# A change to a kernel

A Trainium2 kernel in raw Bass. Each change is traced through the code before it is run; then its result is given, and at the end why.

## The inputs

From the reference program:

~~~python
D_MODEL = 1024
BATCH = 1
SEQ = 1024
DEPTH = 2
HEAD_DIM = 64
BRANCH_WIDTH = D_MODEL
A_Q_HEADS = BRANCH_WIDTH // HEAD_DIM
A_KV_HEADS = 2
A_WINDOW = 128
B_Q_HEADS = BRANCH_WIDTH // HEAD_DIM
B_KV_HEADS = 4
B_PAIRS = ((128, 1), (512, 4), (2048, 16))
N_GROUPS = len(B_PAIRS)
BLOCK = 128
ROT_DIM = HEAD_DIM // 4
ROPE_THETA = 500000.0
EPS = 1e-6
N_MIXERS = 2
N_A = (DEPTH + 1) // 2
N_B = DEPTH // 2
A_COLS = (A_Q_HEADS + 2 * A_KV_HEADS) * HEAD_DIM + BRANCH_WIDTH
B_GROUP_COLS = (B_Q_HEADS + 2 * B_KV_HEADS) * HEAD_DIM
B_COLS = N_GROUPS * B_GROUP_COLS + BRANCH_WIDTH
SCALE = HEAD_DIM ** -0.5
GRID_W = 64
CTX_LEN = 256
N_HEADS = 8
KV_HEADS = 2
GROUP = N_HEADS // KV_HEADS
HEAD_DIM_2 = D_MODEL // N_HEADS
Q_DIM = N_HEADS * HEAD_DIM_2
KV_DIM = KV_HEADS * HEAD_DIM_2
AXIS_DIM = HEAD_DIM_2 // 2
AXIS_PAIRS = AXIS_DIM // 2
ROPE_THETA_2 = 10000.0
Q_BLOCK = 128
ATTN_SCALE = 1.0 / math.sqrt(HEAD_DIM_2)
POOL_WINDOWS = (2, 4, 8, 16)
D_FF = 2816
CONV_W = 3
def setup_inputs(seed=0):
    out = dict(first_inputs(seed))
    for name, value in second_inputs(seed + 1).items():
        if name != "x":
            out[name + "_2"] = value
    return out
def setup_inputs(seed=0):
    import zlib
    import numpy as np
    out = dict(_drawn_inputs(seed))
    spreads = {}
    factors = {'norm_a': 8.0,
     'q_gain_a': 8.0,
     'k_gain_a': 8.0,
     'sinks_a': 8.0,
     'norm_b': 8.0,
     'q_gain_b': 8.0,
     'k_gain_b': 8.0,
     'g_pre_mix_2': 30.28,
     'g_post_ffn_2': 23.6,
     'g_q_2': 64.0,
     'g_k_2': 64.0,
     'b_pool_2': 200.0,
     'pool_scale_2': 200.0,
     'conv_b_2': 200.0,
     'c_2': 2.736,
     'ctx_2': 8.0,
     'c_ctx_2': 8.0,
     'b_mod_2': 8.0,
     'g_post_mix_2': 50.023,
     'g_pre_ffn_2': 8.0,
     'w_qkv_2': 8.0,
     'w_o_2': 8.0,
     'w_pool_2': 8.0,
     'w_up_2': 2.721,
     'conv_w_2': 2.99,
     'w_down_2': 2.721}
    for name, (base, spread) in spreads.items():
        noise = np.random.default_rng([zlib.crc32(name.encode()), seed]).standard_normal(out[name].shape)
        drawn = base * np.exp(spread * noise) if base else spread * noise
        out[name] = __import__('jax').numpy.asarray(drawn.astype(out[name].dtype))
    for name, factor in factors.items():
        out[name] = (out[name] * factor).astype(out[name].dtype)
    return out
~~~

## The kernel

This version passes the check below. Parts that the changes do not touch are left out, as marked.

~~~python
from contextlib import ExitStack
import numpy as np
import concourse.bass as bass
from concourse import mybir
F32 = mybir.dt.float32
F32R = mybir.dt.float32r
ALU = mybir.AluOpType
ACT = mybir.ActivationFunctionType
AX_X = mybir.AxisListType.X
P = 128
D = 1024
KT = D // P
# ... lines 13 to 29 left out
class Count:
    made = []
    def __init__(self, nc, ctx, name):
        self.sem, self.base = ctx.enter_context(nc.semaphore(name)), 0
        Count.made.append(self)
    def at(self, n):
        return self.base + n
    def passed(self, n):
        self.base += n
class Core:
    def __init__(self, nc, ctx):
# ... lines 41 to 51 left out
        self.acc_used_act = Count(nc, ctx, "acc_used_act")
# ... lines 53 to 57 left out
        self.turned_used = Count(nc, ctx, "turned_used")
# ... lines 59 to 73 left out
        self.heads_out = Count(nc, ctx, "heads_out")
        self.kq_hi = Count(nc, ctx, "kq_hi")
        self.kq_rows = Count(nc, ctx, "kq_rows")
        self.kq_turned = Count(nc, ctx, "kq_turned")
        self.kq_out_dve = Count(nc, ctx, "kq_out_dve")
        self.kq_out_act = Count(nc, ctx, "kq_out_act")
        self.values = Count(nc, ctx, "values")
# ... lines 81 to 199 left out
    def __init__(self, core, st, w, chunk0=0, at=None):
        self.core, self.w, self.chunk0, self.cw = core, w, chunk0, w.shape[3]
# ... lines 202 to 216 left out
        core, KH = self.core, KT // self.HALVES
# ... lines 218 to 231 left out
        core = self.core
# ... lines 233 to 243 left out
def mixer_out(core, T, unsplit, old, weights, X, modulation, context):
    nc, (t_hi, t_lo), ps = core.nc, T, core.ps
# ... lines 246 to 248 left out
    with ExitStack() as st:
        modulation.buffers(st)
        assert nc.sbuf_base <= context.at
        with nc.Block() as block:
# ... lines 253 to 331 left out
            def _(pe):
# ... lines 333 to 336 left out
                for c in range(CHUNKS):
                    for k in range(KT):
# ... lines 339 to 346 left out
                        if c and k == 0:
                            pe.wait_ge(core.acc_used_dve.sem, core.acc_used_dve.at(TILES // 2))
                            for t in range(CTX_TILES):
                                context.turn(pe, t, ps[:, 2 * t:2 * t + 2, :])
# ... lines 351 to 376 left out
    at = (i % 4) * 2 * P + i // 4
# ... lines 378 to 380 left out
        self.core, self.source = core, source
    def buffers(self, st, tiles):
        core = self.core
# ... lines 384 to 392 left out
        core = self.core
# ... lines 394 to 398 left out
        core, ss, rs = self.core, self.ss[:, s:s + 1], self.rs[:, s:s + 1]
# ... lines 400 to 410 left out
        core = self.core
# ... lines 412 to 416 left out
        core = self.core
# ... lines 418 to 420 left out
def turn(core, tiles, stage, T=None, scale=None, shift=None, plain=None, ahead=None, kept=None):
    nc = core.nc
    pairs = tiles // 2
    with ExitStack() as st:
# ... lines 425 to 427 left out
        with nc.Block() as block:
            def ready(eng, m):
                if shift is not None:
                    eng.wait_ge(core.shifted.sem, core.shifted.at(m + 1))
                else:
                    eng.wait_ge(core.turned_used.sem, core.turned_used.at(2 * m + 6))
# ... lines 434 to 447 left out
            def _(pool):
                stage.pool_start(pool)
                with pool.Fori(0, pairs) as i:
                    for s in range(2):
                        stage.pool(pool, i, s, 2 * i + s)
                    for s in range(2):
                        m = 2 * i + s
                        if shift is not None:
                            pool.wait_ge(core.turned_used.sem, core.turned_used.at(2 * m + 6))
# ... lines 457 to 463 left out
            def _(dve):
                dve.nop().then_inc(core.turned_used.sem, 4)
                dve.nop().then_inc(core.staged.sem, 2)
                with dve.Fori(0, pairs) as i:
                    stage.prepare(dve, i)
                    for s in range(2):
                        m = 2 * i + s
                        dve.wait_ge(core.turned_used.sem, core.turned_used.at(2 * m + 2))
                        stage.dve(dve, i, s, m, rows[:, s]).then_inc(core.staged.sem, 1)
                    for s in range(2):
                        m = 2 * i + s
                        for b in range(2):
# ... lines 476 to 478 left out
                            if scale is None:
                                ins = dve.tensor_copy(dst, src)
                            else:
                                ins = dve.tensor_tensor(dst, src, bcast(scale[:, 4 * b:4 * b + 4], P), ALU.mult)
                            ins.then_inc(core.turned_used.sem, 1)
# ... lines 484 to 492 left out
            def _(pe):
                with pe.Fori(0, pairs) as i:
                    for s in range(2):
                        m = 2 * i + s
                        pe.wait_ge(core.staged.sem, core.staged.at(m + 3))
                        for b in range(2):
                            pe.wait_ge(core.turned_used.sem, core.turned_used.at(2 * m + b + 1))
# ... lines 500 to 516 left out
    core.turned_used.passed(2 * tiles + 4)
# ... lines 518 to 539 left out
class Group:
    def __init__(self, dilation, first, prev, gain, rotary, masks, drams, result=None, earlier=None, gate=None, sink=None, row_factors=None):
# ... lines 542 to 545 left out
        self.dilation, self.first, self.final = dilation, first, result is None
        self.result, self.earlier, self.gate = (None if rows is None else self.by_tiles(rows) for rows in (result, earlier, gate))
# ... lines 548 to 562 left out
class FirstUnit:
    def __init__(self, core, w, raw, units):
        self.core, self.w, self.raw = core, w, raw
# ... lines 566 to 569 left out
        core = self.core
        act.wait_ge(core.unit_raw.sem, core.unit_raw.at(16))
        for k in range(KT):
            act.activation(self.hi[:, k], self.raw[:, k], ACT.Copy).then_inc(core.unit_high.sem, 1)
    def low(self, dve):
        core = self.core
        for k in range(KT):
            dve.wait_ge(core.unit_high.sem, core.unit_high.at(k + 1))
            dve.tensor_tensor(self.lo[:, k], self.raw[:, k], self.hi[:, k].bitcast(F32), ALU.subtract)
    def passed(self):
        self.core.unit_raw.passed(16)
# ... lines 581 to 588 stand in the diff
    EACH = UNITS * TILES
    CONSTANTS = 16 * (2 * NG + len(masks))
    MERGED = EACH if NG > 1 else ITEMS
# ... lines 592 to 597 stand in the diff
        pairs_of_units, rest = divmod(i, 2 * TILES)
        return each * i - of_keys * (pairs_of_units * TILES + max(rest - TILES, 0))
    stored = (core.stored0, core.stored1, core.stored2, core.stored3)
    early = (core.early0, core.early1, core.early2, core.early3)
    gates = (core.gates0, core.gates1)
    with ExitStack() as st:
        raw, w_both = unit_tiles
        w_hi, w_lo = w_both[:, :, 0], w_both[:, :, 1]
        z = core.sb(st, "z", [P, 4, UCOLS])
# ... lines 607 to 612 left out
        vs = core.sb(st, "v_tiles", [P, TILES, HD])
        qT = core.sb(st, "qT", [P, 2, P])
        kT = core.sb(st, "kT", [P, TILES if SHARED else 2, P])
        pr = core.sb(st, "masked_then_probs", [P, 2, QUAD, 2, P])
        pT = core.sb(st, "probsT", [P, 2, QUAD, 2, P])
        U = core.sb(st, "unit_rows", [P, 4, 1 if SHARED else 2, UOUT])
        G = core.sb(st, "gate_rows", [P, 2, QUAD * HD])
        least = core.sb(st, "least_of_both", [P, 2, QUAD])
        wts = core.sb(st, "weights_of_both", [P, 2, 2, QUAD])
        wsum = core.sb(st, "weighted_sums", [P, 2, 2, QUAD])
        extra = core.sb(st, "sink_term", [P, 4, 2, QUAD])
        FILLING = 6
        def z_bank(i):
            return core.ps[:, 7 if isinstance(i, int) and i < FILLING and i % 2 else 0, 0:UCOLS]
        s_bank = core.ps[:, 1:3, :].rearrange("p b (h c k) -> p h b c k", h=2, c=2)
        qbank = core.ps[:, 3, 0:2 * P].rearrange("p (x t) -> p x t", t=P)
        kbank = core.ps[:, 4, 0:P]
        def s_of(h):
            return s_bank[:, h // 2, h % 2]
        o_bank = core.ps[:, 7, 0:QUAD * HD]
        y_bank = core.ps[:, 4, 2 * P:4 * P].rearrange("p (x t) -> p x t", t=P)
        o_columns = core.ps[:, 7, 0:2 * P].rearrange("p (x t) -> p x t", t=P)
        def by_head(rows):
# ... lines 636 to 638 left out
        class At:
            def __init__(self, i, t, group, unit):
# ... lines 641 to 644 left out
                self.here, self.key = (1, t) if SHARED else (self.par, self.par)
                self.heads, self.cols = (QUAD + 1, UCOLS) if self.own_keys else (QUAD, QUAD * HD)
                self.slots = (0, 1) if self.prev else (self.here,)
            def keys(self, rows):
                if not SHARED:
                    return kT[rows] if self.prev else kT[rows, self.par]
                return kT[rows, self.t - 1:self.t + 1] if self.prev else kT[rows, self.t]
        def walk(eng, step):
            def unit(i0, u, cur, before, more):
                for t in range(TILES if cur else DEPTH_):
                    i = i0 + t
                    def at(stage, t=t, i=i):
                        lag = LAG[stage]
                        if isinstance(i, int) and not 0 <= i - lag < ITEMS:
                            return None
                        group = cur if t >= lag else before
                        if group is None:
                            return None
                        return At(i - lag, (t - lag) % TILES, group, u if t >= lag else u - 1)
                    step(eng, at, t, i, u, more)
            before = None
            for n in range(UNITS if SHARED else 0):
                unit(n * TILES, n, groups[0], before, n < UNITS - 1)
                before = groups[0]
            for n, group in enumerate(() if SHARED else groups):
# ... lines 670 to 690 left out
        with nc.Block() as block:
            @block.sync
            def _(sp):
                KH = KT // 2
                def load(u, h):
                    cols = slice(0, UCOLS if not SHARED or u % 2 == 0 else QUAD * HD)
                    sp.dma_start(raw[:, h * KH:(h + 1) * KH, cols], w[u, :, h * KH:(h + 1) * KH, cols]).then_inc((core.raw0, core.raw1)[h].sem, 16)
                def step(sp, at, t, i, u, more):
# ... lines 699 to 702 left out
                    if t in (0, KH) and more:
# ... lines 704 to 707 left out
                        elif has_two_more(u, more):
                            sp.wait_ge(core.split.sem, core.split.at(i + KT))
                            load(u + 2, 0)
                    a = at("fold")
                    if a and not a.g.final:
# ... lines 713 to 718 left out
                    a = at("turn")
# ... lines 720 to 726 left out
                    a = at("turn_probs")
                    if a and a.g.final:
                        if not (isinstance(a.i, int) and a.i - 2 < FINAL):
                            sp.wait_ge(core.gated.sem, core.gated.at(a.i - 2 - FINAL + 1))
# ... lines 731 to 741 left out
                for s in stored:
                    sp.wait_ge(s.sem, s.at(16 * FINAL // 4 + 16))
            @block.gpsimd
            def _(pool):
                def split(u, k):
                    cols = slice(0, UCOLS if not SHARED or u % 2 == 0 else QUAD * HD)
# ... lines 748 to 752 left out
                def step(pool, at, t, i, u, more):
# ... lines 754 to 762 left out
                    elif ahead and isinstance(u, int) and u == NG * UNITS - 1 and 3 <= t < 3 + ahead.RING:
                        ahead.split(pool, 0, t - 3, 16 * NG * UNITS, ITEMS - KT)
                    a = at("out")
                    if a and SHARED:
# ... lines 767 to 771 left out
                    a = at("fold")
                    if a and a.g.final and not SHARED:
                        rows = U[:, a.q, 0, 0:QUAD * HD]
                        pool.wait_ge(gates[a.par].sem, gates[a.par].at(8 * (a.i - a.par) - 8 * FINAL + 16))
# ... lines 776 to 782 left out
                    a = at("scale")
# ... lines 784 to 797 left out
                    a = at("square")
                    if a:
# ... lines 800 to 803 left out
                        if a.own_keys:
                            pool.tensor_copy(vs[:, a.t], z[:, a.q, QK:UCOLS]).then_inc(core.values.sem, 1)
# ... lines 806 to 825 left out
            def _(pe):
                def project_part(a, t, ks):
                    for k in ks:
# ... lines 829 to 833 left out
                        if k == 0:
                            other = isinstance(a.i, int) and 1 <= a.i < FILLING
# ... lines 836 to 843 left out
                def score(a):
# ... lines 845 to 848 left out
                        rows = slice(h % 2 * HD, h % 2 * HD + HD)
                        out = s_of(h) if a.prev else s_of(h)[:, a.here]
                        last = nc.tensor.matmul(out, qT[rows, h // 2], a.keys(rows), start=True, stop=True)
                    last.then_inc(core.scores.sem, 1)
                def turn(a):
                    pe.wait_ge(core.rot_pool.sem, core.rot_pool.at(2 * a.i + 2))
                    for x in range(2):
                        last = nc.tensor.transpose(qbank[:, x], z[:, a.q, x * P:(x + 1) * P], core.ident[:])
                    last.then_inc(core.kq_turned.sem, 1)
# ... lines 858 to 865 stand in the diff
                    filling = isinstance(i, int) and i in (LAG["turn"], LAG["score"])
                    a, b, p = at("score"), at("turn"), at("project")
                    if a and not filling:
                        score(a)
                    if b and not filling:
                        turn(b)
                    if p:
                        project_part(p, t, range(0, KT // 2))
                    if a and filling:
                        score(a)
                        turn(b)
                    a = at("turn_probs")
# ... lines 878 to 888 left out
                    if filling and i == LAG["turn"]:
                        turn(b)
                    a = at("out")
                    if a:
                        if SHARED:
                            newest = min(a.i + LAG["out"] - LAG["turn"], ITEMS - 1)
                            pe.wait_ge(core.gated.sem, core.gated.at(a.i + 1))
                            pe.wait_ge(core.turned_used.sem, core.turned_used.at(a.i + 1))
# ... lines 897 to 900 left out
                        pe.wait_ge(core.values.sem, core.values.at(made(1, a.i + 1)))
# ... lines 902 to 904 left out
                        if SHARED:
# ... lines 906 to 911 left out
                        for h in range(0 if SHARED else QUAD):
# ... lines 913 to 918 left out
                        if not SHARED:
                            last.then_inc(core.pv.sem, 1)
                    a = at("fold")
                    if a and a.g.final and not SHARED:
                        pe.wait_ge(core.gated.sem, core.gated.at(a.i - FINAL + 1))
                        pe.wait_ge(core.turned_used.sem, core.turned_used.at(a.i - FINAL + 1))
                        newest = a.i + LAG["fold"] - LAG["turn"]
# ... lines 926 to 932 left out
            def _(act):
                act.nop().then_inc(core.acc_used_act.sem, 1)
                act.nop().then_inc(core.probs_t_act.sem, 1)
                act.nop().then_inc(core.turned_used.sem, 1)
                act.activation(extra[:, 0, 1], core.ones[:, 0:QUAD], ACT.Exp)
                def step(act, at, t, i, u, more):
                    a = at("fold")
                    if a and SHARED:
                        act.wait_ge(core.turned.sem, core.turned.at(a.i + 1))
                        act.activation(a.g.columns(columns, a.unit, a.t), y_bank, ACT.Copy).then_inc(core.turned_used.sem, 1)
                    a = at("turn")
# ... lines 944 to 948 left out
                    a = at("scale")
                    if a:
# ... lines 951 to 953 left out
                        for h in range(a.heads):
                            act.activation(scaled[:, h * HD:(h + 1) * HD], z[:, a.q, h * HD:(h + 1) * HD], ACT.Copy,
                                           scale=rs[:, a.par, h:h + 1]).then_inc(core.normed.sem, 1)
                    a = at("square")
# ... lines 958 to 962 left out
                    a = at("score")
                    if a:
                        if sinks:
                            act.wait_ge(core.mins.sem, core.mins.at(a.i + 1))
                        for h in range(QUAD):
# ... lines 968 to 973 left out
                            act.activation(x, x, ACT.Exp, bias=own, scale=-1.0, accum_out=total).then_inc(core.probs.sem, 1)
                        if sinks:
                            act.activation(extra[:, a.q, 1], extra[:, a.q, 0], ACT.Exp).then_inc(core.expo.sem, 1)
                    a = at("turn_probs")
# ... lines 978 to 986 left out
                    a = at("project")
                    if a:
# ... lines 989 to 992 left out
                        act.activation(z[:, a.q, 0:a.cols], z_bank(a.i)[:, 0:a.cols], ACT.Copy, scale=factor).then_inc(core.acc_used_act.sem, 1)
                    a = at("fold")
                    if a and a.g.final and not SHARED:
                        act.wait_ge(core.turned.sem, core.turned.at(a.i - FINAL + 1))
                        act.activation(a.g.columns(columns, a.unit - a.g.first, a.t), y_bank, ACT.Copy).then_inc(core.turned_used.sem, 1)
# ... lines 998 to 1006 left out
            def _(dve):
# ... lines 1008 to 1021 left out
                def step(dve, at, t, i, u, more):
                    a = at("fold")
# ... lines 1024 to 1029 left out
                    a = at("score")
                    if a:
                        dve.wait_ge(core.scores.sem, core.scores.at(a.i + 1))
                        if not (isinstance(a.i, int) and a.i < 4):
                            if isinstance(a.i, int) and a.i < FINAL + 4 or not a.g.final:
                                dve.wait_ge(stored[a.q].sem, stored[a.q].at(4 * (a.i - a.q) + 16))
                            else:
                                dve.wait_ge(core.turned.sem, core.turned.at(a.i - 4 - FINAL + 1))
                        dve.wait_ge(core.probs_t.sem, core.probs_t.at(2 * a.i + 2))
                        dve.nop(nofuse=True)
                        for h in range(QUAD):
# ... lines 1041 to 1045 left out
                            dve.tensor_tensor_reduce(out=out, in0=src, in1=mask, scale=1.0, scalar=INF, op0=ALU.add, op1=ALU.min,
# ... lines 1047 to 1055 left out
                    a = at("fold")
                    if a and SHARED:
                        dve.wait_ge(core.pv.sem, core.pv.at(a.i + 1 + 2))
                        dve.wait_ge(core.turned_used.sem, core.turned_used.at(a.i + 1 + 1))
                        rows = a.g.columns(columns, a.unit, a.t)
                        dve.tensor_tensor(rows, o_columns, rows, ALU.mult).then_inc(core.heads_out.sem, 1)
                    a = at("turn")
# ... lines 1063 to 1067 left out
                    a = at("scale")
                    if a:
                        zz, tt = z[:, a.q].rearrange("p (h d) -> p h d", d=HD), scaled[:].rearrange("p (h d) -> p h d", d=HD)
                        dve.wait_ge(core.normed.sem, core.normed.at(made(QUAD + 1, a.i + 1)))
                        dve.wait_ge(core.values.sem, core.values.at(made(1, a.i + 1)))
# ... lines 1073 to 1077 left out
                    a = at("square")
# ... lines 1079 to 1082 left out
                    a = at("turn_probs")
# ... lines 1084 to 1109 left out
                    if a and not SHARED:
                        own, total = U[:, a.q, 0, QUAD * HD:QUAD * HD + QUAD], U[:, a.q, 0, QUAD * HD + QUAD:UOUT]
                        if a.g.earlier is not None:
# ... lines 1113 to 1117 left out
                            if a.g.final:
                                dve.tensor_tensor(wsum[:, a.par, 0], wsum[:, a.par, 0], wsum[:, a.par, 1], ALU.add).then_inc(core.mins.sem, 1)
                                dve.wait_ge(core.mins.sem, core.mins.at(2 * (a.i - FINAL) + 1))
                                dve.reciprocal(wsum[:, a.par, 0], wsum[:, a.par, 0]).then_inc(core.mins.sem, 1)
                                dve.wait_ge(core.mins.sem, core.mins.at(2 * (a.i - FINAL) + 2))
# ... lines 1123 to 1130 left out
                        if a.g.final or a.g.earlier is not None:
# ... lines 1132 to 1142 left out
    for c, each in ((core.normed, QUAD + 1), (core.staged, 2), (core.kq_hi, 1), (core.kq_turned, 2), (core.values, 1)):
        c.passed(made(each, n))
    for s, e in zip(stored, early):
        s.passed(4 * FINAL + 16)
# ... lines 1147 to 1151 left out
    core.turned_used.passed(EACH + 1)
# ... lines 1153 to 1169 left out
def latent_attention(core, q, columns, first, rotary, kT_hi, kT_lo, v, v_low, ahead, first_columns, columns_of_first_head):
# ... lines 1171 to 1180 left out
    with ExitStack() as st:
# ... lines 1182 to 1196 left out
        with nc.Block() as block:
# ... lines 1198 to 1222 left out
            def _(pe):
# ... lines 1224 to 1249 left out
                def turn_probs(pe, n, h, factors_of):
# ... lines 1251 to 1274 left out
                def tile(pe, t, first, more):
                    for h in range(QH2):
                        n, p, j = t * QH2 + h, pair_of(t, h), earlier(t, h)[1]
                        some = not (first and h < 2)
                        turn_probs(pe, n, h, p if some and h % 2 == 0 else None)
# ... lines 1280 to 1301 left out
            def _(pool):
# ... lines 1303 to 1335 left out
                def tile(pool, t, first, more):
                    for h in range(QH2):
# ... lines 1338 to 1346 left out
                        elif not more:
# ... lines 1348 to 1353 left out
            def _(act):
# ... lines 1355 to 1357 left out
                def exps(act, n, h):
                    act.wait_ge(core.mins.sem, core.mins.at(n + 1))
                    b, q4 = h % 2, h % 4
                    act.activation(pr[:, b], s_bank(b)[:, 0:KEYS], ACT.Exp, bias=nb[:, b:b + 1], scale=SCALE,
# ... lines 1362 to 1476 left out
        self.core = core
# ... lines 1478 to 1499 left out
class FeedForward:
# ... lines 1501 to 1504 left out
    def __init__(self, core, combined, base, x_at, y, w_up, w_down, conv, hidden_dram, tail):
        self.core, self.combined, self.y, self.w_up, self.w_down = core, combined, y, w_up, w_down
# ... lines 1507 to 1515 left out
        self.val = place("values", [P, PAIRS, 2, P], F32, x_at + RKB)
# ... lines 1517 to 1536 left out
    def final(self, f):
        return isinstance(f, int) and f == FT - 1
    def slot(self, h, f, s):
        return 2 if h == 1 and self.final(f) else s
# ... lines 1541 to 1546 left out
    def sync(self, sp):
        core, combined, cv, stored, final = self.core, self.combined, self.cv, self.stored, self.final
        def step(sp, f, s):
            if not final(f):
# ... lines 1551 to 1569 left out
        def down(h, f, s):
            if h == 0 and isinstance(f, int) and f == FT - 2:
                sp.wait_ge(core.stored0.sem, core.stored0.at(8 * FT))
            if h == 0 and final(f):
# ... lines 1574 to 1587 left out
        core = self.core
# ... lines 1589 to 1594 left out
        core = self.core
# ... lines 1596 to 1602 left out
        core = self.core
# ... lines 1604 to 1608 left out
    def gpsimd(self, pool):
        core = self.core
        pool.wait_ge(core.x_kept.sem, core.x_kept.at(0))
        pool.nop(nofuse=True)
        def step(pool, f, s):
            if not self.final(f):
# ... lines 1615 to 1621 left out
        core = self.core
# ... lines 1623 to 1630 left out
        core = self.core
# ... lines 1632 to 1640 left out
        core = self.core
# ... lines 1642 to 1645 left out
    def scalar(self, act):
        core, gate, val, cv, bank, final, high = self.core, self.gate, self.val, self.cv, self.bank, self.final, self.high
        conv, stored, downs = self.conv, self.stored, self.downs
        def split(h, f, s):
# ... lines 1650 to 1654 left out
            elif to < 2:
# ... lines 1656 to 1658 left out
        def step(act, f, s):
# ... lines 1660 to 1663 left out
            if not final(f):
# ... lines 1665 to 1671 left out
            if not final(f):
# ... lines 1673 to 1682 left out
            act.activation(cv[:, s], gate[:].rearrange("p j h t -> p (j h t)"), ACT.Identity, scale=conv[:, 1, bass.ds(f, 1)],
                           bias=conv[:, 3, bass.ds(f, 1)]).then_inc(core.gate_mid.sem, 1)
            if final(f):
# ... lines 1686 to 1689 left out
        def down(h, f, s):
            if h == 0 and isinstance(f, int) and f == 0:
                return
            if not final(f):
                split(h, f + 1, 1 - s)
            elif h == 0:
# ... lines 1696 to 1709 left out
        core = self.core
# ... lines 1711 to 1715 left out
        core = self.core
# ... lines 1717 to 1729 left out
    def vector(self, dve):
        core, gate, val, cv, bank, final = self.core, self.gate, self.val, self.cv, self.bank, self.final
# ... lines 1732 to 1745 left out
        def step(dve, f, s):
            if isinstance(f, int) and f == 0:
                self.weight_sums(dve, 1, between=lambda: gate_odd(dve, 0, 0))
            else:
                if not final(f):
                    self.weight_sums(dve, f + 1)
                gate_odd(dve, f, s)
            if final(f):
# ... lines 1754 to 1767 left out
            if final(f):
# ... lines 1769 to 1775 left out
            if not final(f):
# ... lines 1777 to 1782 left out
        def down(h, f, s):
            if h == 0 and isinstance(f, int) and f == 0:
                return
            if not final(f):
                split(h, f + 1, 1 - s)
            elif h == 0:
# ... lines 1789 to 1812 left out
        core = self.core
# ... lines 1814 to 1816 left out
    def tensor(self, pe):
        core, nc, final = self.core, self.core.nc, self.final
        h_hi, h_lo, down_hi, down_lo = self.h_hi, self.h_lo, self.down_hi, self.down_lo
        def first_step(pe):
            for n in self.FIRST_ORDER:
                if n == 0:
                    pe.wait_ge(core.n_low.sem, core.n_low.at(-1))
                elif n == 1:
                    pe.wait_ge(core.combined_low_dve.sem, core.combined_low_dve.at(0))
                elif n == 2:
                    pe.wait_ge(core.combined_low.sem, core.combined_low.at(0))
                elif n == 3:
                    pe.wait_ge(core.parts_act.sem, core.parts_act.at(1))
                elif n == 4:
                    pe.wait_ge(core.parts_dve.sem, core.parts_dve.at(1))
                elif n == 5:
# ... lines 1833 to 1836 left out
        def step(pe, f, s):
            if isinstance(f, int) and f == 0:
                return first_step(pe)
            for n, (w, z, b, start, part) in enumerate(self.ORDER):
# ... lines 1841 to 1843 left out
                elif start:
                    need(pe, core.parts_dve, 5 * f - 10 + (2, 3, 5)[b - 1])
                elif b == 1:
# ... lines 1847 to 1851 left out
        for h in range(2):
            def down(pe, f, s):
                begin, end = isinstance(f, int) and f == 0, final(f)
# ... lines 1855 to 1875 left out
        core = self.core
# ... lines 1877 to 1884 left out
        self.core, self.w = core, w
        core.n += 1
        at = core.nc.alloc_sbuf_tensor_at
# ... lines 1888 to 1900 left out
        core, n = self.core, c * KT + k
# ... lines 1902 to 1912 left out
class OutProjection:
    SLOTS = TILES + 2
    SPLIT_EARLY = KT // 2
    def __init__(self, core, base, X, kept, factor_row, scale, shift, weights, ahead):
        self.core, self.X, self.kept, self.weights, self.combined = core, X, kept, weights, ahead.combined
        self.factor_row, self.scale, self.shift, self.ahead = factor_row, scale, shift, ahead
        at, K = core.nc.alloc_sbuf_tensor_at, RKB // 4
# ... lines 1920 to 1943 left out
        core = self.core
# ... lines 1945 to 1948 left out
        core, weights = self.core, self.weights
# ... lines 1950 to 1972 left out
        core, rs, weights = self.core, self.rs, self.weights
# ... lines 1974 to 1991 left out
    def scalar(self, act):
        core, X, T, ps = self.core, self.X, self.T, self.core.ps
# ... lines 1994 to 1999 left out
        def square(src, junk, out, done, at):
# ... lines 2001 to 2005 left out
        def first_half(m):
            act.wait_ge(core.acc.sem, core.acc.at(m + 1))
            square(ps[:, m, :], self.nrows[:, 0, 0:512], self.ss[:, 0, m:m + 1], core.x_squared, m + 1)
        def second_half(m):
            self.projected(act, m)
            square(ps[:, m % 2, :], ps[:, 6, :], self.ss[:, 1, m:m + 1], core.y_squared, m + 1)
            act.activation(self.rs[:, 0, m:m + 1], self.ss[:, 1, m:m + 1], ACT.Identity, scale=1.0 / D, bias=self.ss[:, 0, m:m + 1])\
               .then_inc(core.y_mean.sem, 1)
        def new_rows(m):
            act.wait_ge(core.x_new.sem, core.x_new.at(m + 1))
            square(X[:, m], ps[:, 6:8, :].rearrange("p b n -> p (b n)"), self.ss[:, 2, m:m + 1], core.n_squared, m + 1)
            act.activation(self.rs[:, 1, m:m + 1], self.ss[:, 2, m:m + 1], ACT.Identity, scale=1.0 / D, bias=core.eps[:]).then_inc(core.n_mean.sem, 1)
        def normed_rows(m):
            act.wait_ge(core.n_rstd.sem, core.n_rstd.at(m + 1))
            need(act, core.n_turned, m - 1)
            act.activation(self.nrows[:, m % 2], X[:, m], ACT.Copy, scale=self.rs[:, 1, m:m + 1]).then_inc(core.n_rows.sem, 1)
        def normed_columns(m):
            act.wait_ge(core.n_turned.sem, core.n_turned.at(m + 1))
            for k in range(4):
                act.activation(self.own(m // 2)[2 * (m % 2)][:, k * P:(k + 1) * P], ps[:, self.turn_bank(m), k * P:(k + 1) * P], ACT.Identity,
                               scale=self.scale[:, k:k + 1], bias=self.shift[:, k:k + 1]).then_inc(core.n_columns.sem, 1)
        def high(m):
# ... lines 2028 to 2032 left out
            elif m >= 4:
# ... lines 2034 to 2051 left out
        act.activation(self.ss[:, 0], self.ss[:, 0], ACT.Identity, scale=1.0 / D, bias=core.eps[:]).then_inc(core.x_mean.sem, 1)
# ... lines 2053 to 2077 left out
    def vector(self, dve):
        core, X, T, rs, ps = self.core, self.X, self.T, self.rs, self.core.ps
# ... lines 2080 to 2090 left out
        def normed_columns(m):
            dve.wait_ge(core.n_turned.sem, core.n_turned.at(m + 1))
            for k in range(4):
                dve.tensor_scalar(self.own(m // 2)[2 * (m % 2) + 1][:, k * P:(k + 1) * P], ps[:, self.turn_bank(m) + 1, k * P:(k + 1) * P],
                                  self.scale[:, 4 + k:5 + k], self.shift[:, 4 + k:5 + k], ALU.mult, ALU.add).then_inc(core.n_columns_dve.sem, 1)
# ... lines 2096 to 2155 left out
        core, nc, ps, T, weights = self.core, self.core.nc, self.core.ps, self.T, self.weights
# ... lines 2157 to 2218 left out
        core, n = self.core, TILES
# ... lines 2220 to 2228 left out
class Final:
    TAKES_SUMS = True
    def __init__(self, core, base, X, kept, factor_row, out):
        self.core, self.X, self.kept, self.factor_row, self.out = core, X, kept, factor_row, out
        at = core.nc.alloc_sbuf_tensor_at
# ... lines 2234 to 2238 left out
        core = self.core
# ... lines 2240 to 2247 left out
        core = self.core
# ... lines 2249 to 2251 left out
        core = self.core
# ... lines 2253 to 2263 left out
    def scalar_tile(self, act, m):
        core = self.core
# ... lines 2266 to 2277 left out
        act.activation(self.rs[:, m:m + 1], self.ss[:, m:m + 1], ACT.Identity, scale=1.0 / D, bias=core.eps[:]).then_inc(core.y_mean.sem, 1)
# ... lines 2279 to 2285 left out
        core, rs = self.core, self.rs
# ... lines 2287 to 2296 left out
        core, y = self.core, self.X[:, m]
# ... lines 2298 to 2308 left out
        core, X = self.core, self.X
# ... lines 2310 to 2321 left out
        core, n = self.core, TILES
# ... lines 2323 to 2325 left out
def opening(core, I, T, X, vec, vcol, nsink, c_row, row_factors, modulation, gate_rows, unit, columns_at):
# ... lines 2327 to 2329 left out
    with ExitStack() as st:
# ... lines 2331 to 2344 left out
        with nc.Block() as block:
# ... lines 2346 to 2381 left out
            def _(pool):
# ... lines 2383 to 2408 left out
                pool.wait_ge(core.values.sem, core.values.at(1))
# ... lines 2410 to 2418 left out
            def _(act):
                act.wait_ge(core.constants.sem, core.constants.at(16))
                for k in range(KT):
                    act.wait_ge(arrived[k].sem, arrived[k].at(16))
                    act.activation(t_hi[:, k], columns[:, k], ACT.Copy, scale=gain[:, k:k + 1]).then_inc(core.hi_done.sem, 1)
# ... lines 2424 to 2432 left out
                for c in range(CHUNKS):
# ... lines 2434 to 2436 left out
                    for m in range(TILES):
                        act.wait_ge(core.acc.sem, core.acc.at(c * TILES + m + 1))
                        act.activation(G[:, m], core.ps[:, m, :], ACT.Silu, scale=row_factors[:, m:m + 1]).then_inc(core.acc_used_act.sem, 1)
            @block.vector
            def _(dve):
                dve.memset(core.ones[:], 1.0)
                dve.memset(core.eps[:], EPS)
                dve.memset(core.minus_half[:], -0.5).then_inc(core.values.sem, 1)
# ... lines 2445 to 2480 left out
    for c, n in ((core.raw0, 32), (core.raw1, 32), (core.ready2, 16), (core.constants, 16), (core.post_row, 16), (core.pre_rows, 16),
                 (core.row_vectors, 16), (core.gate_stored, 16 * TILES * CHUNKS), (core.high, KT * CHUNKS), (core.split, KT * CHUNKS),
                 (core.split_used, (KT - 1) * CHUNKS), (core.acc, TILES * CHUNKS), (core.acc_used_act, TILES * CHUNKS), (core.sq, TILES),
                 (core.links_pool, 1), (core.values, 1), (core.rstd, 1), (core.hi_done, KT), (core.lo_done, KT), (core.expo, 2), (core.beside0, 32)):
        c.passed(n)
class Modulation:
    SLOTS = 3
    def __init__(self, core, w, first, blocks, rows, outs, bias, both=0):
        self.core, self.w, self.first, self.blocks, self.both = core, w, first, blocks, both
# ... lines 2490 to 2498 left out
        core = self.core
        if q >= self.SLOTS:
            sp.wait_ge(core.mod_sums.sem, core.mod_sums.at(self.before(2 * (q - self.SLOTS + 1))))
        at = self.first + 2 * q
        sp.dma_start(self.raw[:, q % self.SLOTS], self.w[at:at + 2].rearrange("b p n -> p b n")).then_inc(self.landed[q % self.SLOTS].sem, 16)
    def products(self, dve, a, b):
        core = self.core
        for n in range(a, b):
# ... lines 2507 to 2510 left out
            for v in range(2 if n < self.both else 1):
# ... lines 2512 to 2514 left out
                dve.tensor_tensor_reduce(out=self.unread[:, i % 2], in0=self.raw[:, q % self.SLOTS, n % 2], in1=self.rows[v], scale=1.0, scalar=0.0,
                                         op0=ALU.mult, op1=ALU.add, accum_out=self.sums[:, v, n:n + 1]).then_inc(core.mod_sums.sem, 1)
    def shift(self, dve):
        core = self.core
# ... lines 2519 to 2527 left out
def out_and_gate(core, T, unsplit, old, kept, weights, w_gate, norm_row, X, modulation, gate_rows, w_unit, units):
    nc, (t_hi, t_lo), ps = core.nc, T, core.ps
    KH, EARLY = KT // 2, 16
    with ExitStack() as st:
# ... lines 2532 to 2562 left out
        with nc.Block() as block:
# ... lines 2564 to 2638 left out
            def _(act):
# ... lines 2640 to 2644 left out
                for m in range(TILES):
# ... lines 2646 to 2652 left out
                    act.activation(rs[:, m:m + 1], ss[:, m:m + 1], ACT.Identity, scale=1.0 / D, bias=core.eps[:]).then_inc(core.y_mean.sem, 1)
# ... lines 2654 to 2776 left out
class Context:
    def __init__(self, core, rows, w, gain, scales, shifts, pre):
        place, at = core.nc.alloc_sbuf_tensor_at, CONTEXT_AT
        self.core, self.rows_dram, self.w, self.gain, self.scales, self.shifts, self.pre = core, rows, w, gain, scales, shifts, pre
# ... lines 2781 to 2786 left out
        self.at = at - 12 * D
# ... lines 2788 to 2791 left out
        core = self.core
# ... lines 2793 to 2800 left out
        core = self.core
# ... lines 2802 to 2805 left out
        core = self.core
# ... lines 2807 to 2811 left out
        core = self.core
# ... lines 2813 to 2819 left out
        core = self.core
# ... lines 2821 to 2826 left out
        core = self.core
        dve.wait_ge(core.y_rstd.sem, core.y_rstd.at(1))
        dve.tensor_scalar(self.C[:, t], self.C[:, t], self.rs[:, t:t + 1], None, ALU.mult).then_inc(core.n_rows.sem, 1)
    def turn(self, pe, t, banks):
        core = self.core
# ... lines 2832 to 2837 left out
    def columns_act(self, act, t):
        core = self.core
        act.wait_ge(core.n_turned.sem, core.n_turned.at(t + 1))
        act.wait_ge(core.x_new.sem, core.x_new.at(4))
        for k in range(KT):
            column, turned = self.turned(t, k)
            act.activation(column, turned, ACT.Identity, scale=self.pre[:, 0, k:k + 1], bias=self.shifts[0][:, k:k + 1]).then_inc(core.n_columns.sem, 1)
    def columns_dve(self, dve, t):
        core = self.core
# ... lines 2847 to 2851 left out
        core, made = self.core, (self.core.n_columns, self.core.n_columns_dve)[t]
# ... lines 2853 to 2855 left out
        core = self.core
# ... lines 2857 to 2860 left out
        core, n = self.core, CTX_TILES
# ... lines 2862 to 2865 left out
class FirstQueries:
    def __init__(self, core, st, front, X, tables, gain):
        self.core, self.X, self.tables, self.gain_dram = core, X, tables, gain
# ... lines 2869 to 2879 left out
    def square(self, act):
        core = self.core
# ... lines 2882 to 2889 left out
        core, done = self.core, self.core.first_query
# ... lines 2891 to 2896 left out
    def turn(self, dve):
        core, done = self.core, self.core.first_query
# ... lines 2899 to 2917 left out
        core = self.core
# ... lines 2919 to 2921 left out
class Latents:
# ... lines 2923 to 2925 left out
        self.core, self.X, self.kept, self.w, self.gain_k_dram = core, X, kept, w, gain_k
# ... lines 2927 to 2929 left out
        at = core.nc.alloc_sbuf_tensor_at
# ... lines 2931 to 2954 left out
        core = self.core
# ... lines 2956 to 2973 left out
        core, t4 = self.core, self.t
# ... lines 2975 to 3009 left out
    def scalar(self, act):
        core, ps = self.core, self.core.ps
        def square(t):
# ... lines 3013 to 3017 left out
            act.activation(self.rs[:, t:t + 1], self.ss[:, t:t + 1], ACT.Identity, scale=1.0 / D, bias=core.eps[:]).then_inc(core.y_mean.sem, 1)
# ... lines 3019 to 3072 left out
        core, ps, t4 = self.core, self.core.ps, self.t
# ... lines 3074 to 3147 left out
    def tensor(self, pe):
        core, nc, ps = self.core, self.core.nc, self.core.ps
        def product(t, c, ks, bank, done=None):
# ... lines 3151 to 3161 left out
        def turn(t):
# ... lines 3163 to 3208 left out
        core, n = self.core, ALL_TILES
# ... lines 3210 to 3220 left out
        self.core, self.vcol, self.mod, self.pre_ffn = core, vcol, mod, pre_ffn
        self.gain = vcol("g_pre_mix")
    def vector(self, dve, cols):
        core, vcol, mod, pre_ffn = self.core, self.vcol, self.mod, self.pre_ffn
# ... lines 3225 to 3238 left out
class PoolMix:
    TAKES_SUMS = True
    def __init__(self, core, base, x_at, X, kept, rows, I, scale, shift, ahead):
        self.core, self.X, self.kept, self.rows, self.I = core, X, kept, rows, I
        self.scale, self.shift, self.combined, self.ahead = scale, shift, ahead.combined, ahead
        core.n += 1
        def at(name, shape, dt, offset):
            return core.nc.alloc_sbuf_tensor_at(f"{name}_{core.n}", shape, dt, offset=base + int(offset * RKB))
# ... lines 3247 to 3292 left out
        core, I = self.core, self.I
# ... lines 3294 to 3319 left out
        core, H, L, a = self.core, self.H, self.L, 2 * p
# ... lines 3321 to 3323 left out
        before = [part[a - 1][P - 8:P] for part in (H, L)] if p else []
        after = [part[a + 2][0:8] for part in (H, L)] if p < PAIRS - 1 else []
        ends = [part[0][0:16] for part in (H, H, L)] if p == 0 else [part[TILES - 1][P - 16:P] for part in (H, H, L)] if p == PAIRS - 1 else []
        landed = (core.beside0, core.beside1)[p % 2]
        at = 0
# ... lines 3329 to 3335 left out
        core = self.core
# ... lines 3337 to 3340 left out
        core = self.core
# ... lines 3342 to 3371 left out
        core, h = self.core, self.h[:, m % 2]
# ... lines 3373 to 3376 left out
        core = self.core
# ... lines 3378 to 3398 left out
    def square(self, act, src, junk, out, done, n):
# ... lines 3400 to 3403 left out
    def mean(self, act, m, ss, rs, done):
        act.wait_ge(*self.squared[-1])
        act.activation(rs[:, m:m + 1], ss[:, m:m + 1], ACT.Identity, scale=1.0 / D, bias=self.core.eps[:]).then_inc(done.sem, 1)
    def square_new(self, act, m, junk):
        core = self.core
# ... lines 3409 to 3412 left out
        core = self.core
# ... lines 3414 to 3422 left out
        core = self.core
# ... lines 3424 to 3449 left out
    def scalar(self, act):
        core, X, ps = self.core, self.X, self.core.ps
        def square_sums(m):
# ... lines 3453 to 3456 left out
            act.activation(self.ss_y[:, m:m + 1], self.ss_y[:, m:m + 1], ACT.Identity, scale=1.0 / D, bias=core.eps[:]).then_inc(core.gate_mid.sem, 1)
# ... lines 3458 to 3477 left out
        def normed_rows(m):
            act.wait_ge(core.n_rstd.sem, core.n_rstd.at(m + 1))
            act.activation(self.nrows[m % 2][:], X[:, m], ACT.Copy, scale=self.rs_n[:, m:m + 1]).then_inc(core.n_rows.sem, 1)
        def normed_columns(m):
            act.wait_ge(core.n_turned.sem, core.n_turned.at(m + 1))
            for k in range(4):
                act.activation(self.own(m // 2)[2 * (m % 2)][:, k * P:(k + 1) * P], ps[:, 6, k * P:(k + 1) * P], ACT.Identity,
                               scale=self.scale[:, k:k + 1], bias=self.shift[:, k:k + 1]).then_inc(core.n_columns.sem, 1)
# ... lines 3486 to 3551 left out
        core = self.core
# ... lines 3553 to 3578 left out
        core = self.core
# ... lines 3580 to 3587 left out
        core = self.core
# ... lines 3589 to 3591 left out
        core, X = self.core, self.X
# ... lines 3593 to 3610 left out
    def vector(self, dve):
        core, X, ps = self.core, self.X, self.core.ps
# ... lines 3613 to 3634 left out
        def normed_columns(m):
            dve.wait_ge(core.n_turned.sem, core.n_turned.at(m + 1))
            for k in range(4):
                dve.tensor_scalar(self.own(m // 2)[2 * (m % 2) + 1][:, k * P:(k + 1) * P], ps[:, 7, k * P:(k + 1) * P],
                                  self.scale[:, 4 + k:5 + k], self.shift[:, 4 + k:5 + k], ALU.mult, ALU.add).then_inc(core.n_columns_dve.sem, 1)
# ... lines 3640 to 3718 left out
        core, nc, ps, H, L, B = self.core, self.core.nc, self.core.ps, self.H, self.L, self.B
# ... lines 3720 to 3794 left out
        core, n = self.core, TILES
# ... lines 3796 to 3845 left out
def build(nc, I, out, stop=None):
    with ExitStack() as ctx:
        core = Core(nc, ctx)
        core.ps = ctx.enter_context(nc.psum_tensor("ps", [P, 8, 512], F32))
        core.ident = core.sb(ctx, "identity", [P, P])
        core.ones = core.sb(ctx, "ones", [P, P])
        core.minus_half = core.sb(ctx, "minus_half", [P, 24])
# ... lines 3853 to 3862 left out
        rows_dram = nc.dram_tensor("row_vectors", (6, D), F32, kind="Internal").ap()
# ... lines 3864 to 3880 left out
        x_dram = nc.dram_tensor("x_kept", (P, TILES, D), F32, kind="Internal").ap()
# ... lines 3882 to 3901 left out
        T = split_columns(columns_stack)
# ... lines 3903 to 3950 left out
        final = Final(core, base, X, x_dram, rows_dram[4], out)
# ... lines 3952 to 4067 left out
~~~

## The check

Each version is built for the chip and then run in the instruction-level simulator with its race detector on. The run must end, and the outputs must be finite and agree with the reference within bounds. A version can fail by a data race, a semaphore race, a deadlock, NaN or inf, wrong values, a read of memory that it has not written, or a refusal by the build. The simulator fills memory that was never written with NaN and refuses most reads of bytes that still belong to an earlier tile.

## Change 1, to the kernel above

~~~diff
--- before.py
+++ after.py
@@ -581,8 +581,6 @@
         self.core.unit_high.passed(KT)
 def mixer(core, T, w, groups, masks, columns, unit_tiles, ahead=None, by_fours=None):
     nc, (t_hi, t_lo) = core.nc, T
-    LAG = {"project": 0, "square": 1, "scale": 2, "turn": 3, "score": 4, "turn_probs": 5, "out": 6, "fold": 7}
-    DEPTH_ = max(LAG.values())
     NG = len(groups)
     ITEMS = NG * UNITS * TILES
     QK = (QUAD + 1) * HD
@@ -592,6 +590,8 @@
     FINAL = ITEMS - EACH
     sinks = groups[0].sink is not None
     SHARED = groups[0].shared
+    LAG = {"project": 0, "square": 1, "scale": 2, "turn": 3, "score": 4, "turn_probs": 5, "out": 6 if SHARED else 5, "fold": 7 if SHARED else 6}
+    DEPTH_ = max(LAG.values())
     def made(each, i, of_keys=1):
         if not SHARED:
             return each * i
@@ -858,8 +858,8 @@
                     if SHARED:
                         if a.i >= 4:
                             pe.wait_ge(core.turned_used.sem, core.turned_used.at(a.i - 4 + 2))
-                    elif a.g.final and not (isinstance(a.i, int) and a.i - 5 < FINAL):
-                        pe.wait_ge(core.turned_used.sem, core.turned_used.at(a.i - 5 - FINAL + 2))
+                    elif a.g.final and not (isinstance(a.i, int) and a.i - 4 < FINAL):
+                        pe.wait_ge(core.turned_used.sem, core.turned_used.at(a.i - 4 - FINAL + 2))
                     if a.own_keys:
                         nc.tensor.transpose(kbank, z[:, a.q, QUAD * HD:UCOLS], core.ident[:]).then_inc(core.kq_turned.sem, 1)
                 def step(pe, at, t, i, u, more):
~~~

### Trace

1. The diff, hunk by hunk.
 - Hunk 1 removes `LAG` and `DEPTH_` from the top of `mixer`.
 - Hunk 2 puts them after `SHARED`. With `SHARED`, "out" and "fold" stay 6 and 7. Otherwise they become 5 and 6, and `DEPTH_` becomes 6. This touches `o_bank` (bank 7), `y_bank` (bank 4), the rings `U`, `G` and `pT`, and `pv`, `gated`, `turned` and `turned_used`.
 - Hunk 3 changes the unshared wait in PE `turn` from `a.i - 5` to `a.i - 4`. This touches `kbank` and `y_bank`, both in bank 4.

2. Is `LAG` read before its new place? `NG`, `ITEMS`, `QK` and `FINAL` do not use it, and `SHARED` is assigned one line above. `walk` and the engine bodies come later, so the names resolve.

3. Hunk 3, bank 4. In step t PE turns item t-3. In step t-1 it folded t-1-6 = t-7, which is (t-3)-4. ACT opens `turned_used` with a nop worth 1 and adds 1 per final item j, so j is copied at j-FINAL+2. With j = a.i-4 this is the printed expression. First trip: item FINAL+4 waits for 2, the copy of item FINAL. ACT makes that copy at the end of its step t-1, needing only PE work through that step. The new count fits the new lag, and no cycle forms.

4. The other side of bank 4: PE's fold uses `newest = a.i + LAG["fold"] - LAG["turn"]`, now a.i+3. In step t, with a.i = t-6, that is t-3, the item just turned. The formula follows the lag.

5. Ring `U`, four slots. DVE's score of item i runs in step i+4 and waits for item i-4 through `stored` or `turned`. That item now folds in step i+2 instead of i+3, so the awaited event is earlier and the ring has more room.

6. Gate rows, two slots. SP at "turn_probs" waits `gated.at(a.i - 2 - FINAL + 1)`. In step t that is item t-7, folded in step t-1 now. Satisfiable; the pool's matching wait goes by item number.

7. "out" now shares a step with "turn_probs". On PE the `turn_probs` block precedes `out`, so item t-5 is transposed and then multiplied. The copies into `pT` come from ACT and DVE in their step t. ACT's inputs before that point (scores of t-4, turned columns of t-3) are issued by PE earlier in step t. PE may stall, but the printed order shows no cycle. The exact `pT` waits are left out.

8. Bank 7 during filling. `z_bank(i)` picks bank `7 if isinstance(i, int) and i < FILLING and i % 2 else 0`, with `FILLING = 6` unchanged. Items 1, 3 and 5 therefore project into `ps[:, 7, 0:UCOLS]`. `o_bank` is `ps[:, 7, 0:QUAD * HD]`, the same bank from the same column 0. Under the old lag the first "out" (item 0) was in step 6. Now it is in step 5, where project takes item 5 into bank 7.

9. Who separates them? PE in step 5 does score 1, turn 2, `project_part(p, t, range(0, KT // 2))` for item 5, `turn_probs` 0, then `out` 0. ACT in step 5 runs `turn_probs` for item 0 and only afterwards `act.activation(z[:, a.q, 0:a.cols], z_bank(a.i)...)`, the read of bank 7 for item 5. So a wait by PE on ACT's probability copies does not cover this read. The printed `values` wait for item 0 asks for one tile of V, made in step 1, and does not cover it either.

10. Was there a closing order before? Item 6 falls out of `1 <= a.i < FILLING` and returns to bank 0; its project came before `out` of item 0 in step 6, all of item 5 having been projected in step 5. Its exact wait is left out, as are lines of `out`. In step 5 that predecessor no longer stands in front of `out`. If the second half of item 5's projection falls after `out`, the two accumulations even share columns.

11. Is the overlap harmful? PE would write bank 7 while ACT reads the same bank and columns. The Trainium skill's PSUM page says that two engines on one bank and quadrant at once collide, with no arbitration. It can also replace `z` of item 5 by attention output.

12. Weighing: the bank-4 count, the rings and the gate rows follow the new lag. The filling bank does not: `FILLING` still covers item 5, projected in the step that now holds the first `out`. No printed wait orders ACT's read of item 5 before PE's write to `o_bank`. The forecast is a data race in bank 7, ahead of any wrong values it would cause; a left-out wait in `out` is the remaining doubt.

Verdict before the run: it fails with a data race (chance of passing: 13 in 100).

### Result

The version failed with a data race.

~~~text
PsumBankConflict: PSUM bank conflict (core 0): PE WRITE(ps) and the earlier Activation READ(ps) both use PSUM bank 7, partitions 0-31, and nothing orders them: the earlier instruction is Activation instruction #596 and engine PE is only synchronized with Activation instructions through #595.
Prior Instruction I-14491 : ACT Activation wait:S[kq_turned]>=52 out=[dt.float32@z_72_set+384:[[1536, 128], [1, 384]]] in=[dt.float32@ps_set+3584:[[4096, 128], [1, 384]], 0, 1, 0] func=ActivationFunctionType.Copy  update:S[acc_used_act]++1
Current Instruction I-10000 :  PE Matmult wait:S[heads_out]>=34 out=[dt.float32@ps_set+3584:[[4096, 64], [1, 64]]] in=[dt.float32@v_tiles_79_set:[[512, 128], [1, 64]], dt.float32@probsT_83_set:[[2048, 128], [1, 64]]] start_tensor_calc=True stop_tensor_calc=True tile_size=(128, 64) tile_position=(0, 0) 
~~~

## Trying a fix

Steps 8 to 12 found this fault. `ps_set+3584` is 7 * 512, bank 7; the Activation read fills `z` from +384, slot 1, item 5; the `Matmult` reads `v_tiles` and `probsT` at offset 0, item 0's `out`. The repair must return item 5 to bank 0 when `out` lags 5, so `FILLING` should follow `LAG["out"]`.

~~~diff
--- before.py
+++ after.py
@@ -622,5 +622,5 @@
         wsum = core.sb(st, "weighted_sums", [P, 2, 2, QUAD])
         extra = core.sb(st, "sink_term", [P, 4, 2, QUAD])
-        FILLING = 6
+        FILLING = LAG["out"]
         def z_bank(i):
             return core.ps[:, 7 if isinstance(i, int) and i < FILLING and i % 2 else 0, 0:UCOLS]
~~~

Unshared, only items 1 and 3 use bank 7, and `z_bank` and `other` change together. Item 5 then likely waits for ACT's copy of item 4, as later items must for one bank; that covers the copy of item 3 before the first `out`. ACT makes it in step 4, so no cycle shows. Shared keeps 6. The left-out project waits, and `pT` or merge counts tied to the old lag, remain risks, but the printed rings have room. Chance of passing: 77 in 100.

The patched version passed the check.

The run confirms that following `LAG["out"]` cures the fault; the patched version was not run on a chip. The change keeps its lags. It likely gives up item 5's overlap with item 4's copy, but that rests on left-out project waits, as the forecast's "likely" said. "The repair must return item 5 to bank 0" is too strong: a wait in PE's `out` for ACT's copy of item 5 would be another place, though that was not run. Hunk 3 was not tested alone.

## Why change 1 failed

At the old lag the first "out" came in step 6. What kept ACT's read of item 5 in bank 7 ahead of it was likely the left-out wait at the start of item 6's projection, which PE issues before that "out" and which asked for ACT's copy of item 5.

A chip is exposed too: by the Trainium skill's PSUM page, TensorE writing a bank and quadrant while ScalarE reads it raises an error and can return wrong data.

The trace in hindsight. The forecast was right. Steps 8 and 9 decided it, and they hold. The result confirms the pair and settles step 12's doubt that a left-out wait in `out` might order them: it does not.

Step 7 leaves the `pT` waits open, and step 10 rests on left-out lines for item 6's wait and item 5's second half. Its overlapping accumulations likely did not occur, since the message puts ACT's read of item 5, which should follow the finished projection, before PE's write. The patched version excludes them, because item 5 moves to bank 0.

To carry over. When a pipeline lag is shortened, check every constant that encoded the old lag, here the number of filling items that borrow a later stage's PSUM bank. Then check whether the later stage's wait still reaches past the other engine's last read of that bank.
